# A change to a kernel

A Trainium2 kernel in raw Bass. Each change is traced through the code before it is run; then its result is given, and at the end why.

## The inputs

From the reference program:

~~~python
D_MODEL = 1024
BATCH = 1
SEQ = 1024
DEPTH = 1
DEC_BATCH = 8
DEC_SEQ = 8
PAST_LEN = 2048
PAGE_SIZE = 128
MIX_A = 512
A_GROUPS = 4
A_GW = MIX_A // A_GROUPS
CHUNK = 128
N_HEADS = 8
N_KV = 2
HEAD_DIM = 64
GQA = N_HEADS // N_KV
MIX_B = N_HEADS * HEAD_DIM
WINDOW = 128
IN_COLS = 2 * MIX_A + (N_HEADS + 2 * N_KV) * HEAD_DIM
REL_BUCKETS = 32
REL_MAX_EXACT = REL_BUCKETS // 2
REL_MAX_DIST = 128
N_MEM = 256
MEM_HEADS = 4
MEM_HEAD_DIM = 128
MEM_INNER = MEM_HEADS * MEM_HEAD_DIM
PEER_HEADS = 8
PEER_KEYS = 128
PEER_N = PEER_KEYS * PEER_KEYS
PEER_HALF = 128
PEER_QDIM = 2 * PEER_HALF
PEER_TOPK = 16
PEER_BLOCK = 128
EPS = 1e-6
kernel_name = 'hymba_gmlp_swa_peer_step'
~~~

The reference program's inputs, by name, type and shape:

~~~text
x_prompt: float32 [1, 1024, 1024]
x_sample: float32 [8, 8, 1024]
mem_prompt: float32 [1, 256, 1024]
cache_swa_k: float32 [1, 8, 128, 2, 64]
cache_swa_v: float32 [1, 8, 128, 2, 64]
cache_mem_k: float32 [1, 8, 256, 4, 128]
cache_mem_v: float32 [1, 8, 256, 4, 128]
norm_mix_g: float32 [1, 1024]
w_in: float32 [1, 1024, 1792]
ln_v_g: float32 [1, 512]
ln_v_b: float32 [1, 512]
spatial_w: float32 [1, 4, 128, 128]
spatial_b: float32 [1, 4, 128]
attn_sinks: float32 [1, 8]
rel_bias: float32 [32, 8]
norm_a_out_g: float32 [1, 512]
norm_b_out_g: float32 [1, 512]
w_out: float32 [1, 1024, 1024]
norm_mem_g: float32 [1, 1024]
norm_memsrc_g: float32 [1, 1024]
w_mq: float32 [1, 1024, 512]
w_mk: float32 [1, 1024, 512]
w_mv: float32 [1, 1024, 512]
w_mo: float32 [1, 512, 1024]
norm_ffn_g: float32 [1, 1024]
peer_wq: float32 [1, 1024, 2048]
peer_keys: float32 [1, 8, 2, 128, 128]
peer_u: float32 [1, 16384, 1024]
peer_v: float32 [1, 16384, 1024]
norm_final_g: float32 [1024]
~~~

## The kernel

This version passes the check below. Parts that the changes do not touch are left out, as marked.

~~~python
import numpy as np
import concourse.bass as bass
from concourse import mybir
from concourse.alu_op_type import AluOpType as ALU
F32 = mybir.dt.float32
F32R = mybir.dt.float32r
U32 = mybir.dt.uint32
ACT = mybir.ActivationFunctionType
AX = mybir.AxisListType
D = 1024
DC = D // 128
SEQ, DEC_B, DEC_L = 1024, 8, 8
SAMPLE = DEC_B * DEC_L
T = SEQ + SAMPLE
NT = SEQ // 128
GRP = 4
NH, NKV, HD = 8, 2, 64
MIXC = 512
KV = NKV * HD
IN_COLS = 2 * MIXC + NH * HD + 2 * KV
Q0, K0 = 2 * MIXC, 2 * MIXC + NH * HD
WIN = 128
SKEYS = WIN + DEC_L
NMEM, MH, MD = 256, 4, 128
MW = MH * MD
PH, PK, TOPK = 8, 128, 16
HK = PH * TOPK
NEG = -1e30
GONE = -3.0e38
EPS = 1e-6
BUCKETS = 32
TOEP = 384
TG = [(0, 364), (364, 364), (728, 360)]
NG = len(TG)
NQB = 2 * PH
NB = NQB + PK
SELECT0 = NQB + 2
PICK = 5
PICKED = SELECT0 + PICK * (NT + 1)
GATE0 = PICKED + 2
QUADS = T // 4
GATE1 = GATE0 + QUADS // 4
HALF = 16
QUAD = 4
TURN = NB - QUAD
NQUAD = PK // QUAD
OGRP = 2 * (NT + 1)
O_BANKS = 6
C_ID, C_FLIP, C_TRIL, C_BD, C_IOTA, C_OH, C_MASK, C_ROW = 0, 128, 256, 384, 448, 576, 960, 1344
C_W = C_ROW + SAMPLE
def width(t):
    return SAMPLE if isinstance(t, int) and t == NT else 128
def hymba_step_kernel(nc, x, mem, kTc, vc, mkTc, mvc, swa_k_old, swa_v_old, gains, rows, final, w_in, w_out,
                      wsT, wsS, sbias, sbiasS, rel, sinks, w_mq, w_mk, w_mv, w_mo, wq, keysT, u_t, v_w,
                      consts, y, swa_kp, swa_vp, mem_k, mem_v, swa_ks, swa_vs, chunk_v):
    toep_d = nc.dram_tensor("toeplitz_rows", [NH, TOEP], F32).ap()
    x3_d = nc.dram_tensor("x_before_peer", [T, D], F32).ap()
    hid_d = nc.dram_tensor("hidden_after_gelu", [PK, 128, T], F32).ap()
    gates_d = nc.dram_tensor("gates", [QUADS // HALF, 128, PK, 4 * HALF], F32).ap()
    base0 = nc.sbuf_base
    end = nc.sbuf_usable_end
    cursor = [base0]
    def sb(name, shape, dt=F32):
        size = int(np.prod(shape[1:])) * 4
        at = (cursor[0] + 31) // 32 * 32
        cursor[0] = at + size
        assert cursor[0] <= end, (name, cursor[0] - end)
        return nc.alloc_sbuf_tensor_at(name, shape, dt, offset=at)
    cst = sb("cst", [128, C_W])
    gain = sb("gain", [128, 6, DC])
    half = sb("half", [128, 8])
    ssq = sb("ssq", [128, 16])
    rst = sb("rst", [128, 16])
    var = sb("var", [128, 16])
    zero8 = sb("zero8", [128, 8])
    ident = cst[:, C_ID:C_ID + 128]
    common = cursor[0]
    xres = sb("xres", [128, NT + 1, D])
    xn = sb("xn", [128, D])
    xT = sb("xT", [128, DC, 128])
    sq = sb("sq", [128, D])
    sink = sb("sink", [128, NH])
    ab = cursor[0]
    win = sb("win", [128, DC, IN_COLS])
    wout = sb("wout", [128, DC, D])
    bias = sb("bias", [128, NH, 2 * WIN])
    kv = sb("kv", [128, NT + 1, 2 * KV])
    kTa = sb("kTa", [128, 2 * WIN])
    ktile = sb("ktile", [128, KV])
    z = sb("z", [128, 2 * MIXC])
    qT = sb("qT", [128, 4, 128])
    sc = sb("sc", [128, NH, 2 * WIN])
    PT = sb("PT", [128, NH, 2, 128])
    yA = sb("yA", [128, 2 * MIXC])
    yT = sb("yT", [128, DC, 128])
    vln = sb("vln", [128, MIXC])
    lnrow = sb("lnrow", [128, 2, MIXC])
    wsTs = sb("wsTs", [128, GRP, 128])
    wsSs = sb("wsSs", [SAMPLE, GRP, SAMPLE])
    sbs = sb("sbs", [128, GRP])
    sbsS = sb("sbsS", [SAMPLE, GRP])
    bnst = sb("bnst", [128, GRP, 6])
    bnag = sb("bnag", [128, GRP, 2])
    lnr = sb("lnr", [128, GRP])
    mx = sb("mx", [128, 4, NH])
    den = sb("den", [128, 2, NH])
    relS = sb("relS", [BUCKETS, NH])
    toepS = PT[0:NH, :, :, :].rearrange("p a b c -> p (a b c)")[:, 0:TOEP]
    hank = sc
    kTc_s = sb("kTc_s", [128, DEC_B, WIN])
    cursor[0] = ab
    vc_s = sb("vc_s", [128, DEC_B, KV])
    vnew = sb("vnew", [DEC_L, DEC_B, KV])
    biasS = sb("biasS", [SAMPLE, NH, SKEYS])
    STm = sb("STm", [128, 512])
    STn = sb("STn", [DEC_L, 512])
    PTm = sb("PTm", [128, 512])
    PTn = sb("PTn", [DEC_L, 512])
    oTs = sb("oTs", [HD, 512])
    next_w = cursor[0]
    assert next_w + 2 * DC * MW * 4 <= ab + DC * IN_COLS * 4
    cursor[0] = ab
    mkT = sb("mkT", [128, MH, NMEM])
    mkv = sb("mkv", [128, 2, 2, MW])
    qTm = sb("qTm", [128, MH, 128])
    PTb = sb("PTb", [128, MH, 2, 128])
    Pm = sb("Pm", [128, MH, NMEM])
    mxb = sb("mxb", [128, 4, MH])
    assert cursor[0] <= next_w
    cursor[0] = next_w
    wmk = sb("wmk", [128, DC, MW])
    wmv = sb("wmv", [128, DC, MW])
    mkTc_s = sb("mkTc_s", [128, DEC_B, MH, NMEM])
    mvc_s = sb("mvc_s", [128, DEC_B, 2, MW])
    wmq = sb("wmq", [128, DC, MW])
    wmo = sb("wmo", [128, MH, D])
    oTb = sb("oTb", [128, MH, 128])
    xf = wmk[:, 0:2, :].rearrange("p a (b t) -> p (a b) t", t=128)
    xnc = wmk[:, 2:4, :].rearrange("p a b -> p (a b)")
    cursor[0] = common
    gs = sb("gs", [128, 2, PK, 4 * HALF])
    oneA = sb("oneA", [128, 2, 4, 128], F32R)
    plain = sb("plain", [128, 2, 4, 128])
    oneB = sb("oneB", [128, 2, 4, 2, 128], F32R)
    after_g = cursor[0]
    cursor[0] = common
    skey = sb("skey", [128, NT + 2, 2 * PH, PK])
    assert cursor[0] <= after_g
    cursor[0] = after_g
    xh = sb("xh", [128, DC, T], F32R)
    xl = sb("xl", [128, DC, T], F32R)
    after_x = cursor[0]
    ur = sb("ur", [128, 2, D])
    uh = sb("uh", [128, 2, D], F32R)
    ul = sb("ul", [128, 2, D], F32R)
    hid = sb("hid", [128, 2, T])
    at_sel = cursor[0]
    kys = sb("kys", [128, 2 * PH, PK])
    cursor[0] = at_sel
    selT = sb("selT", [128, 3, T])
    at_v16 = cursor[0]
    v16 = sb("v16", [128, 2 * PH, TOPK])
    i16 = sb("i16", [128, 2 * PH, TOPK], U32)
    top = sb("top", [128, PH, TOPK])
    pos = sb("pos", [128, PH, TOPK], U32)
    prow = sb("prow", [128, 2, HK], U32)
    i16f = sb("i16f", [128, PH, TOPK])
    sel = sb("sel", [128, 2, 3, HK])
    gsum = sb("gsum", [128, 2, PH])
    after_small = cursor[0]
    cursor[0] = at_v16
    gh = sb("gh", [128, T], F32R)
    assert cursor[0] <= after_small
    cursor[0] = common
    vr = sb("vr", [128, 2, D])
    act_in = sb("act_in", [128, 2, T])
    gate_in = sb("gate_in", [128, 2, T])
    vh0 = sb("vh0", [128, QUAD, D], F32R)
    vl0 = sb("vl0", [128, QUAD, D], F32R)
    w0a = sb("w0a", [128, 2, 2 * T], F32R)
    fgain = sb("fgain", [128, D])
    stack = sb("stack", [128, SAMPLE])
    assert cursor[0] <= after_g
    cursor[0] = after_g
    vh1 = sb("vh1", [128, QUAD, D], F32R)
    vl1 = sb("vl1", [128, QUAD, D], F32R)
    w1 = sb("w1", [128, QUAD, 2 * T], F32R)
    assert cursor[0] <= after_x
    acc = sb("acc", [128, NT + 1, D])
    w0b = sb("w0b", [128, 2, 2 * T], F32R)
    vh, vl = (vh0, vh1), (vl0, vl1)
    def wboth(par, j):
        return w1[:, j, :] if par else (w0a, w0b)[j // 2][:, j % 2, :]
    O_ORDER = [NT] + list(range(NT))
    Y_ORDER = [0, 1, 2, 3, NT, 4, 5, 6, 7]
    def slot(t):
        return (t + 1) % (NT + 1)
    cursor[0] = common
    yo = sb("yo", [128, 2, D])
    ysq = sb("ysq", [128, D])
    ps = nc.alloc_psum_tensor("ps", [128, 8, 512], F32)
    def banks(a, n):
        return ps[:, a:a + n, :].rearrange("p a b -> p (a b)")
    sems = {}
    def sem(name):
        if name not in sems:
            sems[name] = nc.alloc_semaphore(name)
        return sems[name]
    def need(e, name, value):
        if not (isinstance(value, int) and value <= 0):
            e.wait_ge(sem(name), value)
    class Chain:
        def __init__(self, e, name):
            self.e, self.name, self.base, self.k, self.off = e, name, 0, 0, 0
        def __call__(self, ins):
            self.mark(ins)
            self.wait()
        def mark(self, ins):
            ins.then_inc(sem(self.name), 1)
            self.k += 1
        def wait(self):
            self.e.wait_ge(sem(self.name), self.off + (self.base + self.k))
        def enter(self, i, start, per):
            self.base += self.k - start * per
            self.k = 0
            self.off, self.per = i * per, per
        def leave(self, end):
            assert self.k == self.per, (self.name, self.k, self.per)
            self.base += end * self.per
            self.k, self.off = 0, 0
    class Drained:
        def __init__(self, e):
            self.e = e
        def __call__(self, ins):
            self.e.drain()
        def mark(self, ins):
            pass
        def wait(self):
            self.e.drain()
    SEEN = []
    def seen(e, name):
        e.sem_inc(sem(name), 1)
        if name not in SEEN:
            SEEN.append(name)
    def wide(ap, n):
        return ap.unsqueeze(len(ap.shape)).to_broadcast([*ap.shape, n])
    CONSTS_IN = 16 * 3
    def known(t, v):
        return isinstance(t, int) and t == v
    LAST = NT
    def pe_transposes(src, dst, p, done):
        for dc in range(DC):
            i = nc.tensor.transpose(dst[:, dc * 128:dc * 128 + p], src[0:p, dc * 128:(dc + 1) * 128],
                                    ident[0:p, 0:p])
        i.then_inc(sem(done), 1)
    def mm_sum(out, pairs, done=None):
        for k, (lhsT, rhs) in enumerate(pairs):
            i = nc.tensor.matmul(out, lhsT, rhs, start=(k == 0), stop=(k == len(pairs) - 1))
        if done:
            i.then_inc(sem(done), 1)
    def projected(e, t):
        e.wait_ge(sem("a_yT"), t * 2)
        e.wait_ge(sem("w_out_in"), 16)
        e.wait_ge(sem("a_q"), t + 1)
        pp = width(t - 1) if isinstance(t, int) else 128
        for half_ in range(2):
            c = slice(half_ * 512, half_ * 512 + 512)
            mm_sum(ps[0:pp, 2 + half_, :], [(yT[:, dc, 0:pp], wout[:, dc, c]) for dc in range(DC)], "a_out")
    def a_pe(e, t, n):
        p = width(t)
        if t is not None and not (isinstance(t, int) and t == 0):
            need(e, "a_y_ready", t)
            pe_transposes(yA, banks(0, 2), width(t - 1) if isinstance(t, int) else 128, "a_yt")
        last = isinstance(t, int) and t == LAST
        first = isinstance(t, int) and t == 0
        if last:
# ... lines 277 to 402 left out
    def at(ap, t):
        return ap[:, t, :] if isinstance(t, int) else ap[:, bass.ds(t, 1), :].squeeze(1)
    def x_square(e, m, src, p, col, name):
        e.drain()
        need(e, "a_rstd", m)
        nc.scalar.activation(sq[0:p, :], src, ACT.Square, accum_out=ssq[0:p, col:col + 1]).then_inc(sem(name), 1)
    def y_squares(e, t, p):
        e.wait_ge(sem("a_yA"), t + 1)
        nc.scalar.activation(sq[0:p, 0:512], yA[0:p, 0:512], ACT.Square, accum_out=ssq[0:p, 1:2]).then_inc(sem("a_yssq"), 1)
        e.wait_ge(sem("a_o_ready"), t + 1)
        nc.scalar.activation(sq[0:p, 512:1024], yA[0:p, 512:1024], ACT.Square, accum_out=ssq[0:p, 2:3]).then_inc(sem("a_yssq"), 1)
# ... lines 414 to 475 left out
    def rsqrt_mean(ch, src, dst, mean, p, c0, c1):
        ch(nc.gpsimd.tensor_scalar(var[0:p, c0:c1], src, mean, EPS, ALU.mult, ALU.add))
        return nc.gpsimd.tensor_tensor(dst, var[0:p, c0:c1], half[0:p, 0:c1 - c0], ALU.pow)
# ... lines 479 to 500 left out
    def gained(dst, src, which, p, lo, cnt):
        return nc.vector.tensor_tensor(dst[:, lo:lo + cnt, 0:p],
                                       src.rearrange("p (c t) -> p c t", t=128)[:, lo:lo + cnt, 0:p],
                                       wide(gain[:, which, lo:lo + cnt], p), ALU.mult)
    def a_scaled(e, n):
        np_ = width(n)
        e.wait_ge(sem("a_rstd"), n + 1)
        need(e, "a_tx", n)
        nc.vector.tensor_scalar(xn[0:np_, :], at(xres, n)[0:np_, :], rst[0:np_, 0:1], None, ALU.mult).then_inc(sem("a_xn"), 1)
# ... lines 510 to 628 left out
    def m_turn_dve(e):
        e.wait_ge(sem("a_yt"), NT + 1)
        e.wait_ge(sem("a_out"), NT * 2)
        for k in range(2):
            gained(yT, banks(0, 2), 1, SAMPLE, k * 4, 4).then_inc(sem("a_yT"), 1)
        m_scaled(e, 1)
        m_gained(e, 1)
        for k in range(2):
            c = slice(k * 512, k * 512 + 512)
            e.wait_ge(sem("a_out"), NT * 2 + k + 1)
            nc.vector.tensor_tensor(xres[0:SAMPLE, NT, c], xres[0:SAMPLE, NT, c], ps[0:SAMPLE, 2 + k, :],
                                    ALU.add).then_inc(sem("a_xmid"), 1)
    def setup_pe(e):
        e.wait_ge(sem("const_in"), CONSTS_IN)
        nc.tensor.matmul(ps[0:NH, 4, 0:TOEP], relS[:, :], cst[0:BUCKETS, C_OH:C_OH + TOEP], start=True,
                         stop=True).then_inc(sem("toep_mm"), 1)
    def bias_pe(e):
        e.wait_ge(sem("toep_moved"), 16 * 2)
        for k in range(4):
            nc.tensor.matmul(ps[:, 4 + k, :], cst[:, C_FLIP:C_FLIP + 128],
                             hank[:, 2 * k:2 * k + 2, :].rearrange("p a b -> p (a b)"),
                             start=True, stop=True).then_inc(sem("bias_mm"), 1)
    def setup_dve(e):
        nc.vector.memset(half[:, :], -0.5).then_inc(sem("half_ready"), 1)
        e.wait_ge(sem("const_in"), CONSTS_IN)
        e.wait_ge(sem("toep_mm"), 1)
        nc.vector.tensor_tensor(toepS, ps[0:NH, 4, 0:TOEP], cst[0:NH, C_MASK:C_MASK + TOEP], ALU.add).then_inc(sem("toep_sb"), 1)
    def bias_dve(e):
        for k in range(4):
            e.wait_ge(sem("bias_mm"), k + 1)
            nc.vector.tensor_copy(bias[:, 2 * k:2 * k + 2, :].rearrange("p a b -> p (a b)"), ps[:, 4 + k, :]).then_inc(sem("bias_ready"), 1)
    def ws_dve(e):
        e.wait_ge(sem("tokens_ws_in"), 16 * 4)
        nc.vector.tensor_tensor(wsTs[:], wsTs[:], cst[:, C_TRIL:C_TRIL + 128].unsqueeze(1).to_broadcast([128, GRP, 128]),
                                ALU.mult).then_inc(sem("ws_ready"), 1)
        nc.vector.tensor_tensor(wsSs[:], wsSs[:], cst[0:SAMPLE, C_BD:C_BD + SAMPLE].unsqueeze(1).to_broadcast([SAMPLE, GRP, SAMPLE]),
                                ALU.mult).then_inc(sem("ws_ready"), 1)
    def s_bias_pe(e):
        e.wait_ge(sem("bias_ready"), 4)
        e.wait_ge(sem("a_o_ready"), NT)
        e.wait_ge(sem("a_kT"), NT + 1)
        for k in range(4):
            i = nc.tensor.matmul(ps[0:SAMPLE, 4 + k, 0:2 * SKEYS].rearrange("p (h s) -> p h s", h=2),
                                 cst[0:DEC_L, C_ROW:C_ROW + SAMPLE], bias[0:DEC_L, 2 * k:2 * k + 2, 0:SKEYS],
                                 start=True, stop=True)
        i.then_inc(sem("s_bias_mm"), 1)
        e.wait_ge(sem("s_bias"), 8)
    def s_bias_dve(e):
        e.wait_ge(sem("s_bias_mm"), 1)
        for k in range(4):
            nc.vector.tensor_copy(biasS[:, 2 * k:2 * k + 2, :],
                                  ps[0:SAMPLE, 4 + k, 0:2 * SKEYS].rearrange("p (h s) -> p h s", h=2)).then_inc(sem("s_bias"), 2)
    def memx(m):
        return PT[:, 4 * m:4 * m + 4, :, :].rearrange("p a b c -> p (a b c)")
    def m_transposes(e, m):
        e.wait_ge(sem("m_xn"), m + 1)
        if m == 0:
            e.wait_ge(sem("s_ot_sb"), 1)
        else:
            e.wait_ge(sem("m_xT"), 2)
        pe_transposes(xn, banks(6, 2), 128, "m_tx")
    def m_products(e, m):
        e.wait_ge(sem("m_xT"), (m + 1) * 2)
        if m == 0:
            e.wait_ge(sem("m_w_in"), 16 * 2)
            e.wait_ge(sem("a_xmid"), NT * 2)
            e.wait_ge(sem("a_q"), NT + 1)
        else:
            e.wait_ge(sem("m_kT"), 1)
        for k, w in enumerate((wmk, wmv)):
            mm_sum(ps[:, 2 + 2 * m + k, :], [(xT[:, dc, :], w[:, dc, :]) for dc in range(DC)], "m_mm")
    def m_keys(e, m):
        e.wait_ge(sem("m_kv"), m * 2 + 1)
        if m == 0:
            e.wait_ge(sem("a_o_ready"), NT + 1)
        for h in range(MH):
            i = nc.tensor.transpose(ps[:, 4 + 3 * m, h * 128:(h + 1) * 128], mkv[:, m, 0, h * 128:(h + 1) * 128], ident)
        i.then_inc(sem("m_ktr"), 1)
    def m_square(e, m):
        e.wait_ge(sem(f"mem_in_{m}"), 16)
        need(e, "m_rstd", m)
        e.drain()
        nc.scalar.activation(sq[:], memx(m), ACT.Square, accum_out=ssq[:, 0:1]).then_inc(sem("m_ssq"), 1)
    def m_act(e, m):
        for k in range(2):
            e.wait_ge(sem("m_mm"), m * 2 + k + 1)
            nc.scalar.activation(mkv[:, m, k, :], ps[:, 2 + 2 * m + k, :], ACT.Copy).then_inc(sem("m_kv"), 1)
    def m_keys_act(e, m):
        e.wait_ge(sem("m_ktr"), m + 1)
        nc.scalar.activation(mkT[:, :, m * 128:(m + 1) * 128], ps[:, 4 + 3 * m, :].rearrange("p (h t) -> p h t", h=MH),
                             ACT.Copy).then_inc(sem("m_kT"), 1)
    def m_pool(e, ch, m):
        e.wait_ge(sem("m_ssq"), m + 1)
        need(e, "m_xn", m)
        rsqrt_mean(ch, ssq[:, 0:1], rst[:, 0:1], 1.0 / D, 128, 0, 1).then_inc(sem("m_rstd"), 1)
    def m_scaled(e, m):
        e.wait_ge(sem("m_rstd"), m + 1)
        need(e, "m_tx", m)
        nc.vector.tensor_scalar(xn[:], memx(m), rst[:, 0:1], None, ALU.mult).then_inc(sem("m_xn"), 1)
    def m_gained(e, m):
        e.wait_ge(sem("m_tx"), m + 1)
        if m == 0:
            e.wait_ge(sem("a_qmm"), NT + 1)
        else:
            e.wait_ge(sem("m_mm"), 2)
        for k in range(2):
            gained(xT, banks(6, 2), 3, 128, k * 4, 4).then_inc(sem("m_xT"), 1)
    ORD = [0, NT] + list(range(1, NT))
    def b_steps():
        real = lambda i: i if 0 <= i <= NT else None
        return [(real(i - 2), real(i - 1), real(i), real(i - 4)) for i in range(NT + 3)]
# ... lines 740 to 822 left out
    def x_transposes(e, c, bank):
        e.wait_ge(sem("c_xn"), c + 1)
        need(e, "c_xf", c)
        if c == NT:
            e.wait_ge(sem("b_xmid"), (NT + 1) * 2)
        else:
            e.wait_ge(sem("b_xT"), min(c + 4, NT + 1) * 2)
        pe_transposes(xnc, banks(bank, 2), width(ORD[c]), "c_tx")
    def b_square(e, m):
        if m <= NT:
            mp = width(ORD[m])
            if m == 1:
                e.wait_ge(sem("a_xmid"), (NT + 1) * 2)
            need(e, "b_rstd", m)
            nc.scalar.activation(sq[0:mp, :], xres[0:mp, ORD[m], :], ACT.Square, accum_out=ssq[0:mp, 0:1]).then_inc(sem("b_xssq"), 1)
    def x_square_of(e, c):
        p = width(ORD[c])
        e.wait_ge(sem("b_xmid"), (c + 1) * 2)
        need(e, "c_rstd", c)
        e.drain()
        nc.scalar.activation(sq[0:p, :], xres[0:p, ORD[c], :], ACT.Square, accum_out=ssq[0:p, 8:9]).then_inc(sem("c_xssq"), 1)
    def x_high(e, c):
        e.wait_ge(sem("c_xf"), c + 1)
        nc.scalar.activation(xh[:, :, cols(ORD[c])], xf[:, :, 0:width(ORD[c])], ACT.Copy).then_inc(sem("xh_ready"), 1)
# ... lines 847 to 882 left out
    def b_pool(e, ch, m):
        mp = width(ORD[m])
        e.wait_ge(sem("b_xssq"), m + 1)
        need(e, "b_xn", m)
        rsqrt_mean(ch, ssq[0:mp, 0:1], rst[0:mp, 0:1], 1.0 / D, mp, 0, 1).then_inc(sem("b_rstd"), 1)
    def x_pool(e, ch, c):
        p = width(ORD[c])
        e.wait_ge(sem("c_xssq"), c + 1)
        need(e, "c_xn", c)
        rsqrt_mean(ch, ssq[0:p, 8:9], rst[0:p, 8:9], 1.0 / D, p, 8, 9).then_inc(sem("c_rstd"), 1)
    def b_scaled(e, x):
        if x <= NT:
            px = width(ORD[x])
            e.wait_ge(sem("b_rstd"), x + 1)
            need(e, "b_tx", x)
            nc.vector.tensor_scalar(xn[0:px, :], xres[0:px, ORD[x], :], rst[0:px, 0:1], None, ALU.mult).then_inc(sem("b_xn"), 1)
    def x_scaled(e, c):
        p = width(ORD[c])
        e.wait_ge(sem("c_rstd"), c + 1)
        need(e, "c_tx", c)
        nc.vector.tensor_scalar(xnc[0:p, :], xres[0:p, ORD[c], :], rst[0:p, 8:9], None, ALU.mult).then_inc(sem("c_xn"), 1)
    def x_gained(e, c, bank):
        p = width(ORD[c])
        e.wait_ge(sem("c_tx"), c + 1)
        need(e, "xh_ready", c)
        for k in range(2):
            i = nc.vector.tensor_tensor(xf[:, 4 * k:4 * k + 4, 0:p],
                                        ps[:, bank + k, :].rearrange("p (c t) -> p c t", t=128)[:, :, 0:p],
                                        wide(gain[:, 4, 4 * k:4 * k + 4], p), ALU.mult)
        i.then_inc(sem("c_xf"), 1)
    def x_low(e, c):
        p = width(ORD[c])
        e.wait_ge(sem("xh_ready"), c + 1)
        nc.vector.tensor_tensor(xl[:, :, cols(ORD[c])], xf[:, :, 0:p], xh[:, :, cols(ORD[c])].bitcast(F32),
                                ALU.subtract).then_inc(sem("xl_ready"), 1)
# ... lines 918 to 961 left out
    def cols(t):
        return slice(t * 128, t * 128 + width(t))
    def h_bank(g, k):
        return (g * NG + k) % 4
# ... lines 966 to 968 left out
        e.wait_ge(sem("u_lo"), g + 1)
# ... lines 970 to 986 left out
    def key_scores(e, c):
        e.wait_ge(sem("gelu"), (c + 1) * NG)
        if c == 0:
            e.wait_ge(sem("keys_in"), 16)
        for ch in range(3):
            n = 3 * c + ch
            need(e, "keys_sb", n - 3)
            for t in range(4 * ch, min(4 * ch + 4, NT + 1)):
                i = nc.tensor.matmul(ps[0:width(t), 4 + n % 4, (t % 4) * 128:(t % 4 + 1) * 128], hid[:, c % 2, cols(t)],
                                     kys[:, c, :], start=True, stop=True)
            i.then_inc(sem("keys_mm"), 1)
    def picks_transposed(e, t, par):
        p = width(t)
        e.wait_ge(sem("c_sel"), t + 1)
        e.wait_ge(sem("keys_sb"), 3 * NQB)
        e.wait_ge(sem("c_selT_turn"), t + 1)
        for k in range(3):
            i = nc.tensor.transpose(ps[:, 6, k * 128:k * 128 + p], sel[0:p, par, k, :], ident[0:p, 0:p])
        i.then_inc(sem("c_selt"), 1)
    def gate_quad(e, n, q):
        e.wait_ge(sem("c_high"), n + 1)
        e.wait_ge(sem("c_low"), n + 1)
        if isinstance(n, int) and n < 2:
            e.wait_ge(sem("c_selT"), NT + 1)
        else:
            e.wait_ge(sem("c_free"), n - 1)
        for k in range(4):
            i = nc.tensor.matmul(ps[:, 4 + 2 * (q % 2) + k // 2, (k % 2) * 256:(k % 2) * 256 + 256], oneA[:, q % 2, k, :],
                                 oneB[:, q % 2, k, :, :].rearrange("p a b -> p (a b)"), start=True, stop=True)
        i.then_inc(sem("c_g"), 1)
    def h_pe(e):
# ... lines 1018 to 1021 left out
        def picking(t, like):
            for j in range(PICK):
                hidden_block(e, SELECT0 + t * PICK + j, SELECT0 + like * PICK + j)
            if like >= 1:
                picks_transposed(e, t - 1, (like - 1) % 2)
        picking(0, 0)
        with e.Fori(1, NT, 4) as t:
            for k in range(4):
                picking(t + k, 1 + k)
        hidden_block(e, PICKED, PICKED)
        picks_transposed(e, NT, NT % 2)
        hidden_block(e, PICKED + 1, PICKED + 1)
        def gating(t, blocks):
            for j in range(blocks):
                hidden_block(e, GATE0 + t * 8 + j, GATE0 + j, t * 32 + j * 4)
        gating(0, 8)
        with e.Fori(1, NT) as t:
            gating(t, 8)
        gating(NT, 4)
        for g in range(GATE1, NB):
            hidden_block(e, g, g)
    def split_high(e, g):
        e.wait_ge(sem(f"u_in_{g % 2}"), (g // 2 + 1) * 16)
        need(e, "hidden", (g - 1) * NG)
        nc.scalar.activation(uh[:, g % 2, :], ur[:, g % 2, :], ACT.Copy).then_inc(sem("u_hi"), 1)
    def quad_gates(n, part):
        return ps[:, 4 + 2 * (n % 2):6 + 2 * (n % 2), :].rearrange("p b (t s j) -> p s j (b t)", t=2, s=2)[:, part, :, :]
    def kept(n):
        s = n % HALF * 4
        return gs[:, n // HALF % 2, :, s:s + 4]
    def gates_high(e, n):
        hf = n // HALF
        e.wait_ge(sem("c_g"), n + 1)
        if n % HALF == 0 and hf >= 2:
            e.wait_ge(sem(f"gates_out_{hf % 2}"), hf // 2 * 16)
        nc.scalar.activation(kept(n), quad_gates(n, 0), ACT.Copy).then_inc(sem("c_ghi"), 1)
    def operand_high(e, n):
        e.wait_ge(sem("c_plain"), n + 1)
        need(e, "c_g", n - 1)
        for k in range(4):
            tok = slice(4 * n + k, 4 * n + k + 1)
            i = nc.scalar.activation(oneB[:, n % 2, k, 0, :], plain[:, n % 2, k, :], ACT.Copy, scale=gh[:, tok].bitcast(F32))
        i.then_inc(sem("c_high"), 1)
    def picks_kept(e, t):
        p = width(t)
        e.wait_ge(sem("c_selt"), t + 1)
        nc.scalar.activation(selT[:, :, cols(t)], ps[:, 6, 0:384].rearrange("p (a b) -> p a b", a=3)[:, :, 0:p],
                             ACT.Copy).then_inc(sem("c_selT"), 1)
        e.wait_ge(sem("c_selT"), t + 1)
        e.sem_inc(sem("c_selT_turn"), 1)
    def operand_next(e, n):
        if n + 2 < QUADS:
            operand_high(e, n + 2)
    def gates_out(e, hf):
        e.wait_ge(sem("c_free"), (hf + 1) * HALF)
        e.dma_start(gates_d[hf], gs[:, hf % 2, :, :]).then_inc(sem(f"gates_out_{hf % 2}"), 16)
    def h_act(e):
        e.sem_inc(sem("c_selT_turn"), 1)
        for g in range(NB):
            for k, (o, w) in enumerate(TG):
                e.wait_ge(sem("hidden"), g * NG + k + 1)
                if k == 0 and g >= 2:
                    if g - 2 < NQB:
                        e.wait_ge(sem("keys_mm"), (g - 1) * 3)
                    else:
                        e.wait_ge(sem(f"hid_out_{g % 2}"), (g - NQB) // 2 * 16)
                if GATE0 <= g < GATE1:
                    gates_high(e, (g - GATE0) * 4 + k)
                    operand_next(e, (g - GATE0) * 4 + k)
                nc.scalar.activation(hid[:, g % 2, o:o + w], ps[:, h_bank(g, k), 0:w],
                                     ACT.Copy if g < NQB else ACT.Gelu_apprx_tanh).then_inc(sem("gelu"), 1)
                if k == 0 and GATE0 + 4 <= g <= GATE1 and (g - GATE0) % 4 == 0:
                    gates_out(e, (g - GATE0) // 4 - 1)
            if g + 2 < NB:
                split_high(e, g + 2)
            if GATE0 <= g < GATE1:
                gates_high(e, (g - GATE0) * 4 + 3)
                operand_next(e, (g - GATE0) * 4 + 3)
            t, j = divmod(g - SELECT0, PICK)
            if 0 <= t <= NT and j == 3:
                p = width(t)
                e.wait_ge(sem("c_cen"), t + 1)
                nc.scalar.activation(sel[0:p, t % 2, 2, :], sel[0:p, t % 2, 2, :], ACT.Exp).then_inc(sem("c_exp"), 1)
            if 1 <= t <= NT and j == PICK - 1:
                picks_kept(e, t - 1)
            if g == PICKED:
                picks_kept(e, NT)
                nc.scalar.activation(gh[:], selT[:, 2, :], ACT.Copy).then_inc(sem("gh_ready"), 1)
            if g == PICKED + 1:
                operand_high(e, 0)
                operand_high(e, 1)
            if g > TURN:
                expert_high(e, g - TURN - 1)
    def split_low(e, g):
        e.wait_ge(sem("u_hi"), g + 1)
        nc.gpsimd.tensor_tensor(ul[:, g % 2, :], ur[:, g % 2, :], uh[:, g % 2, :].bitcast(F32), ALU.subtract).then_inc(sem("u_lo"), 1)
    def h_pool(e):
        for g in range(2, NB):
            split_low(e, g)
    def top16(ch, out16, idx16, vals, cnt):
        for k in range(cnt):
            nc.vector.max(out16[:, k, 0:8], vals[:, k, :])
        ch.wait()
        for k in range(cnt):
            nc.vector.max_index(idx16[:, k, 0:8], out16[:, k, 0:8], vals[:, k, :])
        ch.wait()
        for k in range(cnt):
            nc.vector.match_replace(out=vals[:, k, :], in_to_replace=out16[:, k, 0:8], in_values=vals[:, k, :], imm_value=GONE)
        ch.wait()
        for k in range(cnt):
            nc.vector.max(out16[:, k, 8:16], vals[:, k, :])
        ch.wait()
        for k in range(cnt):
            nc.vector.max_index(idx16[:, k, 8:16], out16[:, k, 8:16], vals[:, k, :])
        ch.wait()
    def picks(e, ch, t, between):
        p = width(t)
        own = skey[0:p, t + 1, :, :]
        flat = own.rearrange("p c n -> p (c n)")
        spare = skey[0:p, t, :, :].rearrange("p c n -> p (c n)")
        cand = flat.rearrange("p (h n) -> p h n", h=PH)
        top16(ch, v16[0:p], i16[0:p], own, 2 * PH)
        between()
        v16v = v16[0:p, :, :].rearrange("p (h s) k -> p h s k", s=2)
        i16v = i16[0:p, :, :].rearrange("p (h s) k -> p h s k", s=2)
        ch(nc.vector.tensor_tensor(flat.rearrange("p (h a b) -> p h a b", h=PH, a=TOPK), wide(v16v[:, :, 0, :], TOPK),
                                   v16v[:, :, 1, :].unsqueeze(2).to_broadcast([p, PH, TOPK, TOPK]), ALU.add))
        top16(ch, top[0:p], pos[0:p], cand, PH)
        need(e, "c_selt", t - 1)
        g2 = sel[0:p, t % 2, 2, :].rearrange("p (h k) -> p h k", h=PH)
        nc.vector.tensor_tensor(g2, top[0:p, :, :], top[0:p, :, 0:1].to_broadcast([p, PH, TOPK]), ALU.subtract).then_inc(sem("c_cen"), 1)
        posf = pos[0:p, :, :].rearrange("p a b -> p (a b)")
        nc.vector.tensor_scalar(prow[0:p, 0, :], posf, 4, None, ALU.logical_shift_right)
        nc.vector.tensor_copy(i16f[0:p, :, :], i16v[:, :, 1, :])
        ch(nc.vector.tensor_scalar(prow[0:p, 1, :], posf, 15, None, ALU.bitwise_and))
        iota16 = cst[0:p, C_IOTA:C_IOTA + TOPK].unsqueeze(1).to_broadcast([p, HK, TOPK])
        for s_, where, keys in ((0, flat, i16v[:, :, 0, :]), (1, spare, i16f[0:p, :, :])):
            slots = where.rearrange("p (c a) -> p c a", a=TOPK)
            heads = where.rearrange("p (h k a) -> p h k a", h=PH, k=TOPK)
            ch(nc.vector.tensor_tensor(slots, iota16, wide(prow[0:p, s_, :], TOPK), ALU.is_equal))
            ch(nc.vector.tensor_tensor(heads, heads, keys.unsqueeze(2).to_broadcast([p, PH, TOPK, TOPK]), ALU.mult))
            ch(nc.vector.tensor_reduce(sel[0:p, t % 2, s_, :], slots, AX.X, ALU.add))
    def softmaxed(e, ch, t):
        p = width(t)
        g2 = sel[0:p, t % 2, 2, :].rearrange("p (h k) -> p h k", h=PH)
        e.wait_ge(sem("c_exp"), t + 1)
        ch(nc.vector.tensor_reduce(gsum[0:p, 0, :], g2, AX.X, ALU.add))
        ch(nc.vector.reciprocal(gsum[0:p, 1, :], gsum[0:p, 0, :]))
        ch(nc.vector.tensor_tensor(g2, g2, wide(gsum[0:p, 1, :], TOPK), ALU.mult))
        e.sem_inc(sem("c_sel"), 1)
    def h_dve(e, ch):
        e.wait_ge(sem("x3_out"), (NT + 1) * 16)
        for n in range(3 * NQB):
            c, q = divmod(n, 3)
            e.wait_ge(sem("keys_mm"), n + 1)
            if q < 2:
                nc.vector.tensor_copy(skey[:, 1 + 4 * q:5 + 4 * q, c, :],
                                      ps[:, 4 + n % 4, :].rearrange("p (t k) -> p t k", t=4)).then_inc(sem("keys_sb"), 1)
            else:
                nc.vector.tensor_copy(skey[0:SAMPLE, NT + 1, c, :], ps[0:SAMPLE, 4 + n % 4, 0:128]).then_inc(sem("keys_sb"), 1)
        e.wait_ge(sem("keys_sb"), 3 * NQB)
        for t in range(NT + 1):
            picks(e, ch, t, (lambda: softmaxed(e, ch, t - 1)) if t else (lambda: None))
        softmaxed(e, ch, NT)
        e.wait_ge(sem("c_selT"), NT + 1)
        e.wait_ge(sem("gh_ready"), 1)
        ch(nc.vector.tensor_tensor(selT[:, 2, :], selT[:, 2, :], gh[:].bitcast(F32), ALU.subtract))
        iota = cst[:, C_IOTA:C_IOTA + 128]
        def operands(n):
            need(e, "c_g", n - 1)
            tok = slice(4 * n, 4 * n + 4)
            if n >= 2:
                e.wait_ge(sem("c_high"), n - 1)
            nc.vector.tensor_tensor(plain[:, n % 2, :, :], iota.unsqueeze(1).to_broadcast([128, 4, 128]),
                                    wide(selT[:, 1, tok], 128), ALU.is_equal).then_inc(sem("c_plain"), 1)
            nc.vector.tensor_tensor(oneA[:, n % 2, :, :], iota.unsqueeze(1).to_broadcast([128, 4, 128]),
                                    wide(selT[:, 0, tok], 128), ALU.is_equal)
            e.wait_ge(sem("c_plain"), n + 1)
            nc.vector.tensor_tensor(oneB[:, n % 2, :, 1, :], plain[:, n % 2, :, :], wide(selT[:, 2, tok], 128),
                                    ALU.mult).then_inc(sem("c_low"), 1)
        def gates_low(n):
            e.wait_ge(sem("c_ghi"), n + 1)
            nc.vector.tensor_tensor(kept(n), kept(n), quad_gates(n, 1), ALU.add).then_inc(sem("c_free"), 1)
        operands(0)
        operands(1)
        for n in range(QUADS):
            if n + 2 < QUADS:
                operands(n + 2)
            gates_low(n)
    def output_quad(e, qd, par):
        e.wait_ge(sem("v_lo"), (qd + 1) * QUAD)
        e.wait_ge(sem("w_lo"), (qd + 1) * QUAD)
        for k in range(OGRP):
            t, h = O_ORDER[k // 2], k % 2
            if known(qd, 0) and k < O_BANKS:
                if k == 0:
                    e.wait_ge(sem("gelu"), NB * NG)
            else:
                e.wait_ge(sem("added"), qd * OGRP + k - O_BANKS + 1)
            c = slice(h * 512, (h + 1) * 512)
            if t == NT:
                parts = [(wboth(par, b)[:, SEQ:SEQ + 2 * SAMPLE], v_[par][:, b, c]) for b in range(QUAD) for v_ in (vh, vl)]
            else:
                low = T + SAMPLE + t * 128
                parts = [(wboth(par, b)[:, o:o + 128], v_[par][:, b, c])
                         for b in range(QUAD) for o, v_ in ((t * 128, vh), (low, vh), (t * 128, vl))]
            mm_sum(ps[:, k % O_BANKS, :], parts, "output")
            if known(qd, NQUAD - 1) and k == 9:
                sample_summed(e)
    def sample_summed(e):
        e.wait_ge(sem("added"), (NQUAD - 1) * OGRP + 2)
        e.wait_ge(sem("stacked"), 1)
        for h in range(2):
            i = nc.tensor.matmul(ps[0:SAMPLE, 6 + h, :], stack[:, :], acc[:, slot(NT), h * 512:(h + 1) * 512], start=True, stop=True)
        i.then_inc(sem("s_sum"), 1)
    def o_pe(e):
        output_quad(e, 0, 0)
        output_quad(e, 1, 1)
        with e.Fori(2, NQUAD - 2, 2) as qd:
            output_quad(e, qd, 0)
            output_quad(e, qd + 1, 1)
        output_quad(e, NQUAD - 2, 0)
        output_quad(e, NQUAD - 1, 1)
    def expert_high(e, b):
        qd, j = divmod(b, QUAD)
        par = qd % 2
        e.wait_ge(sem(f"v_in_{b % 2}"), (b // 2 + 1) * 16)
        if b == 0:
            e.wait_ge(sem("c_g"), QUADS)
        if qd == 1 and j == 0:
            e.wait_ge(sem("hidden"), NB * NG)
        if qd >= 2:
            e.wait_ge(sem("output"), (qd - 1) * OGRP)
        nc.scalar.activation(vh[par][:, j, :], vr[:, b % 2, :], ACT.Copy).then_inc(sem("v_hi"), 1)
        e.wait_ge(sem("gated"), b + 1)
        nc.scalar.activation(wboth(par, j)[:, 0:T], act_in[:, b % 2, :], ACT.Copy).then_inc(sem("w_hi"), 1)
    def o_act(e):
        for b in range(NB - TURN - 1, PK):
            expert_high(e, b)
        for i, t in enumerate(Y_ORDER):
            p = width(t)
            if t == NT:
                e.wait_ge(sem("s_whole"), 2)
            else:
                e.wait_ge(sem("added"), (NQUAD - 1) * OGRP + 2 * t + 4)
            need(e, "y_rstd", i)
            if i == 0:
                e.wait_ge(sem("w_lo"), PK)
            nc.scalar.activation(ysq[0:p, :], acc[0:p, slot(t), :], ACT.Square, accum_out=ssq[0:p, 0:1]).then_inc(sem("y_ssq"), 1)
    def o_pool(e, ch):
        for i, t in enumerate(Y_ORDER):
            p = width(t)
            e.wait_ge(sem("y_ssq"), i + 1)
            need(e, "y_scaled", i)
            rsqrt_mean(ch, ssq[0:p, 0:1], rst[0:p, 0:1], 1.0 / D, p, 0, 1).then_inc(sem("y_rstd"), 1)
    def expert(e, b):
        qd, j = divmod(b, QUAD)
        par = qd % 2
        e.wait_ge(sem(f"act_in_{b % 2}"), (b // 2 + 1) * 16)
        e.wait_ge(sem(f"gate_in_{b % 2}"), (b // 2 + 1) * 16)
        nc.vector.tensor_tensor(act_in[:, b % 2, :], act_in[:, b % 2, :], gate_in[:, b % 2, :], ALU.mult).then_inc(sem("gated"), 1)
        e.wait_ge(sem("v_hi"), b + 1)
        nc.vector.tensor_tensor(vl[par][:, j, :], vr[:, b % 2, :], vh[par][:, j, :].bitcast(F32), ALU.subtract).then_inc(sem("v_lo"), 1)
        e.wait_ge(sem("w_hi"), b + 1)
        w = wboth(par, j)
        nc.vector.tensor_tensor(w[:, T:T + SAMPLE], act_in[:, b % 2, SEQ:T], w[:, SEQ:T].bitcast(F32), ALU.subtract)
        nc.vector.tensor_tensor(w[:, T + SAMPLE:2 * T], act_in[:, b % 2, 0:SEQ], w[:, 0:SEQ].bitcast(F32), ALU.subtract).then_inc(sem("w_lo"), 1)
    def summed(e, qd, k):
        t, h = O_ORDER[k // 2], k % 2
        c = slice(h * 512, h * 512 + 512)
        e.wait_ge(sem("output"), qd * OGRP + k + 1)
        if qd == 0 and k in (0, 4, 12):
            part = (0, 4, 12).index(k)
            e.wait_ge(sem(f"acc_in_{part}"), 32 if part == 0 else 16)
        nc.vector.tensor_tensor(acc[:, slot(t), c], acc[:, slot(t), c], ps[:, k % O_BANKS, :], ALU.add).then_inc(sem("added"), 1)
    def scaled_out(e, i):
        t = Y_ORDER[i]
        p = width(t)
        if i == 0:
            e.wait_ge(sem("final_gain_in"), 16)
        e.wait_ge(sem("y_rstd"), i + 1)
        if i >= 2:
            e.wait_ge(sem(f"y_out_{i % 2}"), i // 2 * 16)
        nc.vector.scalar_tensor_tensor(yo[0:p, i % 2, :], acc[0:p, slot(t), :], rst[0:p, 0:1], fgain[0:p, :],
                                       op0=ALU.mult, op1=ALU.mult).then_inc(sem("y_scaled"), 1)
    def o_dve(e):
        e.wait_ge(sem("c_g"), QUADS)
        for b in range(QUAD):
            expert(e, b)
        e.wait_ge(sem("u_lo"), NB)
        nc.vector.memset(acc[SAMPLE:128, slot(NT), :], 0.0)
        nc.vector.tensor_tensor(stack[:, :], ident[:, 0:SAMPLE], ident[:, SAMPLE:128], ALU.add).then_inc(sem("stacked"), 1)
        e.wait_ge(sem("stacked"), 1)
        cuts = (0, 4, 9, 13, OGRP)
        for qd in range(NQUAD - 1):
            for j in range(QUAD):
                expert(e, (qd + 1) * QUAD + j)
                for k in range(cuts[j], cuts[j + 1]):
                    summed(e, qd, k)
        for k in range(2):
            summed(e, NQUAD - 1, k)
        for i, t in enumerate(Y_ORDER):
            if t == NT:
                e.wait_ge(sem("s_sum"), 1)
                for h in range(2):
                    nc.vector.tensor_copy(acc[0:SAMPLE, slot(NT), h * 512:(h + 1) * 512], ps[0:SAMPLE, 6 + h, :]).then_inc(sem("s_whole"), 1)
            else:
                for h in range(2):
                    summed(e, NQUAD - 1, 2 * t + 2 + h)
            if i >= 1:
                scaled_out(e, i - 1)
        scaled_out(e, NT)
    with nc.Block() as block:
        @block.gpsimd
        def _(pool):
            ch = Chain(pool, "pool_step")
            pool.wait_ge(sem("half_ready"), 1)
            a_pool(pool, ch, None, None)
            a_pool(pool, ch, None, 0)
            a_pool(pool, ch, 0, 1)
            with pool.Fori(1, NT - 2) as t:
                ch.enter(t, 1, 3)
                a_pool(pool, ch, t, t + 1)
                ch.leave(NT - 2)
            a_pool(pool, ch, NT - 2, NT - 1)
# ... lines 1347 to 1420 left out
        def _(sp):
            def load(dst, src, name):
                sp.dma_start(dst, src).then_inc(sem(name), 16)
            load(xres[:, 0, :], x[0:128, :], "x_in_0")
            load(cst[:], consts, "const_in")
            load(relS[:], rel, "const_in")
            load(gain[:], gains, "const_in")
            load(win[:, :, 0:512], w_in[:, :, 0:512], "w_in_0")
            load(sink[:], sinks.partition_broadcast(128), "rows_in")
            load(lnrow[:], rows[0:2, :].partition_broadcast(128), "rows_in")
            load(sbs[:], sbias, "rows_in")
            load(sbsS[:], sbiasS, "rows_in")
            load(win[:, :, 512:1024], w_in[:, :, 512:1024], "w_in_1")
            sp.wait_ge(sem("toep_sb"), 1)
            load(toep_d, toepS, "toep_moved")
            sp.wait_ge(sem("toep_moved"), 16)
            load(hank[:], bass.AP(toep_d.tensor, 0, [[1, 128], [TOEP, NH], [1, 2 * WIN]]), "toep_moved")
            load(win[:, :, 1024:IN_COLS], w_in[:, :, 1024:IN_COLS], "w_in_2")
            load(wsTs[:], wsT, "tokens_ws_in")
            load(wsSs[:], wsS, "tokens_ws_in")
            load(xres[:, 1:NT, :], x[128:SEQ, :].rearrange("(t p) d -> p t d", p=128), "tokens_ws_in")
            load(xres[0:SAMPLE, NT, :], x[SEQ:T, :], "tokens_ws_in")
            load(wout[:], w_out, "w_out_in")
            load(kTc_s[:], kTc, "s_k_in")
            load(swa_ks[:, 0:WIN - DEC_L, :], swa_k_old[:, DEC_L:WIN, :], "swa_old_out")
            load(swa_vs[:, 0:WIN - DEC_L, :], swa_v_old[:, DEC_L:WIN, :], "swa_old_out")
            sp.wait_ge(sem("a_kvsb"), (NT + 1) * 2)
            load(swa_vs[:, WIN - DEC_L:WIN, :].rearrange("b l c -> b l c"), kv[0:SAMPLE, NT, KV:2 * KV], "v_new_out")
            load(swa_ks[:, WIN - DEC_L:WIN, :], kv[0:SAMPLE, NT, 0:KV], "kv_out")
            load(swa_kp, kv[:, NT - 1, 0:KV], "kv_out")
            load(swa_vp, kv[:, NT - 1, KV:2 * KV], "kv_out")
            sp.wait_ge(sem("a_qmm"), NT + 1)
            load(vc_s[:], vc, "s_in")
            sp.wait_ge(sem("v_new_out"), 16)
            load(vnew[:], swa_vs[:, WIN - DEC_L:WIN, :].rearrange("b l c -> l b c"), "s_vnew")
            sp.wait_ge(sem("a_pv"), NT)
            load(memx(0), mem[0:128, :], "mem_in_0")
            load(memx(1), mem[128:256, :], "mem_in_1")
            load(wmk[:], w_mk, "m_w_in")
            load(wmv[:], w_mv, "m_w_in")
            sp.wait_ge(sem("a_vln"), NT + 1)
            load(chunk_v, vln[0:SAMPLE, :], "kv_out")
            sp.wait_ge(sem("swa_old_out"), 32)
            sp.wait_ge(sem("kv_out"), 64)
            sp.wait_ge(sem("a_xmid"), (NT + 1) * 2)
            sp.wait_ge(sem("m_xn"), 2)
            load(wmq[:], w_mq, "w_in_2")
            load(mkTc_s[:], mkTc, "s_k_in")
            load(wmo[:], w_mo, "w_out_in")
            load(mvc_s[:], mvc, "s_in")
            sp.wait_ge(sem("m_kv"), 4)
            load(mem_k.rearrange("(m p) c -> p m c", p=128), mkv[:, :, 0, :], "mem_out")
            load(mem_v.rearrange("(m p) c -> p m c", p=128), mkv[:, :, 1, :], "mem_out")
            def block_in(g):
                if g >= 2:
                    sp.wait_ge(sem("u_lo"), g - 1)
                if g < NQB:
                    load(ur[:, g % 2, :].rearrange("p (c k) -> p c k", c=DC), wq[:, :, g * 128:(g + 1) * 128], f"u_in_{g % 2}")
                else:
                    load(ur[:, g % 2, :], u_t[:, g - NQB, :], f"u_in_{g % 2}")
            for i, t in enumerate(ORD):
                sp.wait_ge(sem("b_xmid"), (i + 1) * 2)
                load(x3_d[t * 128:t * 128 + width(t), :], xres[0:width(t), t, :], "x3_out")
                if t == NT:
                    sp.wait_ge(sem("b_pv"), i + 1)
                    block_in(0)
                    block_in(1)
            sp.wait_ge(sem("mem_out"), 32)
            load(kys[:], keysT, "keys_in")
            def expert_in(b):
                if b == 0:
                    halves = QUADS // HALF
                    sp.wait_ge(sem("c_g"), QUADS)
                    sp.wait_ge(sem("gates_out_0"), (halves + 1) // 2 * 16)
                    sp.wait_ge(sem("gates_out_1"), halves // 2 * 16)
                if b >= 2:
                    sp.wait_ge(sem("v_lo"), b - 1)
                load(vr[:, b % 2, :], v_w[:, b, :], f"v_in_{b % 2}")
                if b < 2:
                    sp.wait_ge(sem(f"hid_out_{b}"), 16)
                else:
                    sp.wait_ge(sem("w_lo"), b - 1)
                load(act_in[:, b % 2, :], hid_d[b], f"act_in_{b % 2}")
                if b >= 2:
                    sp.wait_ge(sem("gated"), b - 1)
                load(gate_in[:, b % 2, :].rearrange("p (h t) -> p h t", t=4 * HALF), gates_d[:, :, b, :].rearrange("h p t -> p h t"), f"gate_in_{b % 2}")
            for g in range(NB):
                if g + 2 < NB:
                    block_in(g + 2)
                if g >= NQB:
                    sp.wait_ge(sem("gelu"), (g + 1) * NG)
                    load(hid_d[g - NQB], hid[:, g % 2, :], f"hid_out_{g % 2}")
                if g >= TURN:
                    expert_in(g - TURN)
            def acc_in(t, n, part):
                load(acc[:, slot(t):slot(t) + n, :], x3_d[t * 128:(t + n) * 128, :].rearrange("(t p) d -> p t d", p=128), f"acc_in_{part}")
            sp.wait_ge(sem("u_lo"), NB)
            load(acc[0:SAMPLE, slot(NT), :], x3_d[SEQ:T, :], "acc_in_0")
            acc_in(0, 1, 0)
            sp.wait_ge(sem("hidden"), NB * NG)
            acc_in(1, 4, 1)
            load(fgain[:], final.partition_broadcast(128), "final_gain_in")
            for k in range(2):
                sp.wait_ge(sem(f"hid_out_{k}"), PK // 2 * 16)
            acc_in(5, NT - 5, 2)
            for b in range(NB - TURN, PK):
                expert_in(b)
            for i, t in enumerate(Y_ORDER):
                sp.wait_ge(sem("y_scaled"), i + 1)
                load(y[t * 128:t * 128 + width(t), :], yo[0:width(t), i % 2, :], f"y_out_{i % 2}")
            sp.wait_ge(sem("y_out_0"), (NT // 2 + 1) * 16)
            sp.wait_ge(sem("y_out_1"), NT // 2 * 16)
            for name in SEEN:
                sp.wait_ge(sem(name), 3 * (NT + 1))
def bucket_constants():
    c = np.zeros((128, C_W), np.float32)
    i = np.arange(128)
    c[:, C_ID:C_ID + 128] = np.eye(128)
    c[:, C_FLIP:C_FLIP + 128] = np.eye(128)[::-1]
    c[:, C_TRIL:C_TRIL + 128] = i[:, None] <= i[None, :]
    s = np.arange(SAMPLE)
    c[:SAMPLE, C_BD:C_BD + SAMPLE] = (s[:, None] // DEC_L == s[None, :] // DEC_L) & (s[:, None] <= s[None, :])
    c[:, C_IOTA:C_IOTA + 128] = i
    exact = BUCKETS // 2
    for m in range(TOEP):
        d = 2 * WIN - 1 - m
        if 0 <= d < WIN:
            large = exact + int(np.float32(np.log(np.float32(max(d, 1)) / np.float32(exact)))
                                / np.float32(np.log(WIN / exact)) * np.float32(BUCKETS - exact))
            c[d if d < exact else min(large, BUCKETS - 1), C_OH + m] = 1.0
        else:
            c[:NH, C_MASK + m] = NEG
    c[:DEC_L, C_ROW:C_ROW + SAMPLE] = np.arange(DEC_L)[:, None] == s[None, :] % DEC_L
    return c
def chunked(w):
    return np.ascontiguousarray(w.reshape(-1, 128, w.shape[-1]).transpose(1, 0, 2))
def by_chunk(v):
    return v.reshape(-1, 128).T
def laid_out(inp):
    a = {k: np.asarray(v) for k, v in inp.items()}
    l0 = {k: v[0] for k, v in a.items()}
    w = a["w_in"][0]
    q = w[:, Q0:K0].reshape(D, NKV, 4, HD).transpose(0, 2, 1, 3).reshape(D, NH * HD)
    gains = np.zeros((128, 6, DC), np.float32)
    gains[:, 0] = by_chunk(l0["norm_mix_g"])
    gains[:, 1] = by_chunk(np.concatenate([l0["norm_a_out_g"], l0["norm_b_out_g"]]))
    gains[:, 2] = by_chunk(l0["norm_mem_g"])
    gains[:, 3] = by_chunk(l0["norm_memsrc_g"])
    gains[:, 4] = by_chunk(l0["norm_ffn_g"])
    wsT = l0["spatial_w"].transpose(2, 0, 1)
    r = lambda k: l0[k].reshape(DEC_B, WIN, KV)
    return dict(
        x=np.concatenate([a["x_prompt"].reshape(SEQ, D), a["x_sample"].reshape(SAMPLE, D)]),
        mem=a["mem_prompt"].reshape(NMEM, D),
        kTc=r("cache_swa_k").transpose(2, 0, 1), vc=r("cache_swa_v").transpose(1, 0, 2),
        mkTc=l0["cache_mem_k"].transpose(3, 0, 2, 1),
        mvc=l0["cache_mem_v"].reshape(DEC_B, 2, 128, MW).transpose(2, 0, 1, 3),
        swa_k_old=r("cache_swa_k"), swa_v_old=r("cache_swa_v"),
        gains=gains, rows=np.stack([l0["ln_v_g"], l0["ln_v_b"]]), final=a["norm_final_g"].reshape(1, D),
        w_in=chunked(np.concatenate([w[:, :Q0], q, w[:, K0:]], axis=1)), w_out=chunked(l0["w_out"]),
        wsT=wsT, wsS=np.tile(wsT[:DEC_L, :, :DEC_L], (DEC_B, 1, DEC_B)),
        sbias=l0["spatial_b"].T, sbiasS=np.tile(l0["spatial_b"].T[:DEC_L], (DEC_B, 1)),
        rel=a["rel_bias"], sinks=a["attn_sinks"].reshape(1, NH),
        w_mq=chunked(l0["w_mq"]), w_mk=chunked(l0["w_mk"]), w_mv=chunked(l0["w_mv"]), w_mo=chunked(l0["w_mo"]),
        wq=chunked(l0["peer_wq"]), keysT=l0["peer_keys"].reshape(2 * PH, PK, 128).transpose(2, 0, 1),
        u_t=l0["peer_u"].reshape(PK, PK, DC, 128).transpose(3, 1, 2, 0).reshape(128, PK, D),
        v_w=l0["peer_v"].reshape(PK, PK, D), consts=bucket_constants())
OUTS = dict(y=(T, D), swa_kp=(WIN, KV), swa_vp=(WIN, KV), mem_k=(NMEM, MW), mem_v=(NMEM, MW),
            swa_ks=(DEC_B, WIN, KV), swa_vs=(DEC_B, WIN, KV), chunk_v=(SAMPLE, MIXC))
def kernel(**inputs):
    import concourse.bacc as bacc
    from concourse.bass_utils import run_bass_kernel_spmd
    nc = bacc.Bacc("TRN2", target_bir_lowering=False, num_devices=1)
    arrays = {k: np.ascontiguousarray(v) for k, v in laid_out(inputs).items()}
    args = {k: nc.dram_tensor(k, v.shape, mybir.dt.from_np(v.dtype), kind="ExternalInput").ap() for k, v in arrays.items()}
    outs = {k: nc.dram_tensor("out_" + k, s, F32, kind="ExternalOutput").ap() for k, s in OUTS.items()}
    hymba_step_kernel(nc, **args, **outs)
    r = run_bass_kernel_spmd(nc, [arrays], core_ids=[0]).results[0]
    o = {k: r["out_" + k] for k in OUTS}
    return (o["y"][:SEQ].reshape(1, SEQ, D), o["y"][SEQ:].reshape(DEC_B, DEC_L, D),
            o["swa_kp"].reshape(1, 1, WIN, NKV, HD), o["swa_vp"].reshape(1, 1, WIN, NKV, HD),
            o["mem_k"].reshape(1, 1, NMEM, MH, MD), o["mem_v"].reshape(1, 1, NMEM, MH, MD),
            o["swa_ks"].reshape(1, DEC_B, WIN, NKV, HD), o["swa_vs"].reshape(1, DEC_B, WIN, NKV, HD),
            o["chunk_v"].reshape(1, DEC_B, DEC_L, GRP, MIXC // GRP))
~~~

## The check

Each version is built for the chip and then run in the instruction-level simulator with its race detector on. The run must end, and the outputs must be finite and agree with the reference within bounds. A version can fail by a data race, a semaphore race, a deadlock, NaN or inf, wrong values, a read of memory that it has not written, or a refusal by the build. The simulator fills memory that was never written with NaN and refuses most reads of bytes that still belong to an earlier tile. The race detector takes semaphore waits and drains, with what follows from them, as order. Queue order serves between TensorE's matmuls and transposes, except in the row-tile case below; on another engine it does not order a compute instruction's write after an earlier compute instruction's read, whatever the distance. It also counts as data races, when nothing orders them, two engines on one PSUM bank and 32-partition quadrant, reads included; two matmuls from different row tiles of one tiling mode into one bank and quadrant; and two Pool instructions in which different Q7 cores both read or both write the same 16 partitions, the cores being counted from each operand's start partition. A wait on an engine's compute instruction covers its earlier compute instructions. Most reads of SBUF or PSUM bytes last written under another tensor's name are refused, padding included.

## Change 1, to the kernel above

~~~diff
--- before.py
+++ after.py
@@ -42,7 +42,7 @@
 GATE1 = GATE0 + QUADS // 4
 HALF = 16
 QUAD = 4
-TURN = NB - QUAD
+TURN = GATE1 + 3
 NQUAD = PK // QUAD
 OGRP = 2 * (NT + 1)
 O_BANKS = 6
@@ -1110,7 +1110,7 @@
             if g == PICKED + 1:
                 operand_high(e, 0)
                 operand_high(e, 1)
-            if g > TURN:
+            if TURN < g <= TURN + QUAD:
                 expert_high(e, g - TURN - 1)
     def split_low(e, g):
         e.wait_ge(sem("u_hi"), g + 1)
@@ -1256,7 +1256,7 @@
         e.wait_ge(sem("gated"), b + 1)
         nc.scalar.activation(wboth(par, j)[:, 0:T], act_in[:, b % 2, :], ACT.Copy).then_inc(sem("w_hi"), 1)
     def o_act(e):
-        for b in range(NB - TURN - 1, PK):
+        for b in range(QUAD, PK):
             expert_high(e, b)
         for i, t in enumerate(Y_ORDER):
             p = width(t)
@@ -1510,7 +1510,7 @@
                 if g >= NQB:
                     sp.wait_ge(sem("gelu"), (g + 1) * NG)
                     load(hid_d[g - NQB], hid[:, g % 2, :], f"hid_out_{g % 2}")
-                if g >= TURN:
+                if TURN <= g < TURN + QUAD:
                     expert_in(g - TURN)
             def acc_in(t, n, part):
                 load(acc[:, slot(t):slot(t) + n, :], x3_d[t * 128:(t + n) * 128, :].rearrange("(t p) d -> p t d", p=128), f"acc_in_{part}")
@@ -1523,7 +1523,7 @@
             for k in range(2):
                 sp.wait_ge(sem(f"hid_out_{k}"), PK // 2 * 16)
             acc_in(5, NT - 5, 2)
-            for b in range(NB - TURN, PK):
+            for b in range(QUAD, PK):
                 expert_in(b)
             for i, t in enumerate(Y_ORDER):
                 sp.wait_ge(sem("y_scaled"), i + 1)
~~~

### Trace

1. The hunks in order.
 - `TURN = GATE1 + 3`: the block index at which expert loads start.
 - h_act: `if TURN < g <= TURN + QUAD`, which places `expert_high(e, g - TURN - 1)`. It touches vh0, w0a, w0b, vr, act_in, `v_hi` and `w_hi`.
 - o_act: starts at `QUAD`.
 - SP block loop: `if TURN <= g < TURN + QUAD`, which places `expert_in`. It touches vr, act_in and gate_in.
 - SP tail loop: starts at `QUAD`.

2. Numbers. NQB=16, NB=144, SELECT0=18, PICKED=63, GATE0=65, QUADS=272, GATE1=133. TURN goes from 140 to 136. Old: SP issued b=0..3 at g=140..143; ACT ran b=0..2 at g=141..143 and b=3 in o_act. New: SP issues b=0..3 at g=136..139; ACT runs b=0..3 at g=137..140. Both tails cover 4..127, so each b occurs exactly once.

3. Are the gates complete by g=136? `gates_out` runs for g=69..133, hf=0..16, giving 9 on `gates_out_0` and 8 on `gates_out_1`. `expert_in(0)` waits for 9*16 and 8*16 and for `c_g` 272. All of these come before g=136, so the waits can be met.

4. Does the new interleaving lock up? First trip: ACT g=137 runs `split_high(139)`, fed by SP `block_in(139)` at g=137, then `expert_high(0)`, fed at SP g=136. Middle trip: SP g=138 needs `gelu` 417, which is ACT's g=138 after expert 0, then `v_lo` 1 and `w_lo` 1 from DVE expert 0. Last trip: SP g=139 needs `gelu` 420 and `v_lo` 2, `w_lo` 2; ACT g=140 runs `expert_high(3)` with `v_in_1` 32 from SP g=139. At ACT g=141 the `hid_out_1` wait is 62*16, and block 139's store is the 62nd. No cycle appears in the printed lines.

5. Do the early expert buffers cover live data? From `common`: vr 0..8192, act_in to 16896, gate_in to 25600, vh0 to 41984, vl0 to 58368, w0a to 75776. Beneath lie gs (65536), oneA, plain and oneB, all finished by the `c_g` and `gates_out` waits. w0b starts 34816 bytes past after_x; hid ends at 33280. Beneath w0b are selT and gh, whose last readers precede `c_g` 272. `expert_high(3)` writing `w0b[:,1]` at g=140 is therefore clear of hid.

6. Is each hid_d row complete before its earlier load? For b=2, row 2 is stored at g=18. ACT waits `hid_out_0` 32 at g=20 before its `gelu`, and SP has waited on that `gelu`. This closes.

7. What else leaned on expert 3 being after the loop? In o_dve, after experts 0..3 come `e.wait_ge(sem("u_lo"), NB)` and `nc.vector.memset(acc[SAMPLE:128, slot(NT), :], 0.0)`. slot(8)=0. acc starts at after_g + 16384+16384+34816 = after_g+67584. xh and xl are 34816 each, so xl ends at after_g+69632. The memset covers the last 2048 bytes of xl on partitions 64..127: dc=7, tokens 576..1087.

8. Are all readers of xl done? hidden_block is partly left out, but `xl` is the low half prepared for the hidden products, and the printed kernel has no other consumer. Old order: expert(3) waited `v_hi` 4, issued in o_act after the gelus of g=143, which waited `hidden` 432. New order: `v_hi` 4 and `w_hi` 4 come at the end of ACT g=140, which implies only `hidden` 423.

9. Does `u_lo` 144 supply the missing order? Pool's `split_low(143)` waits `u_hi` 144. `split_high(143)` runs at ACT g=141 and waits `hidden` (143-1)*3 = 426, i.e. blocks 0..141. Hidden block 143 itself begins with `e.wait_ge(sem("u_lo"), g + 1)`, the same value 144. PE reading xl for block 143 and DVE's memset are thus released together. SP's latest contribution is `block_in(143)` at g=141, after `gelu` 423. Nothing orders the pair.

10. Other acc writers: SP's acc_in loads follow its `gelu` 432 wait at g=143, so they are ordered. vh1 and w1 writes at b=4 keep `wait_ge(sem("hidden"), NB * NG)`. Only the memset is exposed.

11. Weighing: the counts and progress hold, while the memset over xl's tail has lost its implied wait for the last hidden blocks. The missing order is there on every schedule, so the detector should report it even if values survived. The forecast is a data race between PE's reads of xl and DVE's memset of acc. The one reservation is that the xl read sits in left-out lines.

Verdict before the run: it fails with a data race (chance of passing: 5 in 100).

### Result

The version failed with a data race.

~~~text
RaceCondition: Single-core race (core 0)
READ(xl_113) without proper synchronization with prior op WRITE(acc_140) which is DVE instruction #2864, but this READ is only synchronized with DVE instructions through #2860.
Prior Instruction I-9936 : DVE Memset wait:S[u_lo]>=144 out=[dt.float32@acc_140_set+589824:[[9216, 64], [1, 1024]]] mode=Const constant=0 
Current Instruction I-20790 :  PE Matmult out=[dt.float32@ps_set+1536:[[4096, 128], [1, 364]]] in=[dt.float32r@xl_113_set+7980:[[8704, 128], [1, 364]], dt.float32r@uh_115_set+896:[[2048, 128], [1, 128]]] start_tensor_calc=False stop_tensor_calc=False tile_size=(128, 128) tile_position=(0, 0) 
~~~

## Trying a fix

Step 9 found this fault: `acc_140_set+589824` is the memset from partition 64, and `xl_113_set+7980` is dc 7 from token 364, reaching into step 7's overlap. DVE waits only `u_lo` 144. The repair must make that memset wait for `hidden` 432, keeping the earlier experts.

~~~diff
--- before.py
+++ after.py
@@ -1310,4 +1310,5 @@
             expert(e, b)
         e.wait_ge(sem("u_lo"), NB)
+        e.wait_ge(sem("hidden"), NB * NG)
         nc.vector.memset(acc[SAMPLE:128, slot(NT), :], 0.0)
         nc.vector.tensor_tensor(stack[:, :], ident[:, 0:SAMPLE], ident[:, SAMPLE:128], ALU.add).then_inc(sem("stacked"), 1)
~~~

`hidden` 432 comes with PE's last hidden product, so every read of xl precedes the memset. `u_lo` 144 still covers ur. The wait can be met: experts 0 to 3 are already done on DVE, and the last hidden blocks need only ACT, Pool and SP. No count or space total changes. The remaining risk is another order, hidden by the first message, between the earlier experts and left-out lines. Chance of passing: 92 in 100.

The patched version passed the check.

The check confirms that waiting for `hidden` 432 closes the race; the patched version was not run on a chip. It cures the fault and keeps the earlier experts. It gives up only the overlap of the memset and the `stack` sum with the last hidden blocks. "must make that memset wait for `hidden` 432" is too strong: a wait for `gelu` 432 would also do. "DVE waits only `u_lo` 144" omits `w_hi` 4, which implies `hidden` 423.

## Why change 1 failed

The check's rule decides: waits, with what follows from them, order two engines. Before the change, `expert(3)` needed `v_hi` 4, issued after the last block's gelus, so the wait on `u_lo` never had to cover `xl`. The Trainium skill's architecture overview calls unsynchronised access between independent engines a real hazard, so a chip could multiply zeros into the hidden products.

The trace in hindsight. The trace's forecast of a data race was right. Steps 7 to 9 decided it: the 2048-byte overlap, the lost `hidden` 432, and `u_lo` 144 reaching only 426. Step 9 puts "PE reading xl for block 143" beside the memset. That pair is unordered too, but the reported bank 3 with the first half of `uh` likely belongs to block 142, which the step's own "blocks 0..141" leaves uncovered as well. Steps 8 and 11 rested on the left-out body of `hidden_block` for the `xl` read; the message shows that read. The patched version added the wait that these steps found missing.

To carry over. When work is moved earlier in one engine's stream, look at what follows it on the engines that wait for it. A write there into overlaid memory may have been ordered only by the old position, so compute the overlap in bytes and how far the remaining wait reaches.
